# A change to a kernel

A Trainium2 kernel in raw Bass. Each change is traced through the code before it is run; then its result is given, and at the end why.

## The inputs

From the reference program:

~~~python
D_MODEL = 1024
BATCH = 1
SEQ = 512
DEPTH = 1
DEC_BATCH = 8
DEC_SEQ = 4
PAST_LEN = 2048
PAGE_SIZE = 128
DN_HEADS = 8
DN_HEAD_DIM = 128
DN_WIDTH = DN_HEADS * DN_HEAD_DIM
CONV_W = 4
DN_CONV_CH = 3 * DN_WIDTH
DN_CHUNK = 64
NSA_HEADS = 16
NSA_KV_HEADS = 2
NSA_GROUP = NSA_HEADS // NSA_KV_HEADS
NSA_HEAD_DIM = 64
NSA_WIDTH = NSA_HEADS * NSA_HEAD_DIM
NSA_KV_WIDTH = NSA_KV_HEADS * NSA_HEAD_DIM
CMP_BLOCK = 32
CMP_STRIDE = 16
CMP_RATIO = CMP_BLOCK // CMP_STRIDE
SLC_BLOCK = 64
N_SELECT = 16
WINDOW = 512
Q_BLOCK = 64
N_EXPERTS = 64
TOP_K = 6
N_GROUPS = 8
TOPK_GROUPS = 4
D_EXPERT = 256
D_SHARED = 256
ROUTED_SCALE = 2.5
MOE_BLOCK = 128
D_IN_PROJ = 4 * DN_WIDTH + 2 * DN_HEADS + NSA_WIDTH + 6 * NSA_KV_WIDTH + 3 * NSA_HEADS + 2 * D_MODEL
DEEPNORM_ALPHA = (2.0 * DEPTH) ** 0.25
DEEPNORM_BETA = (8.0 * DEPTH) ** -0.25
LN_EPS = 1e-5
RMS_EPS = 1e-6
NEG = -1e30
FORCE_BONUS = 1e6
F32 = jnp.float32
kernel_name = 'hybrid_gdn_nsa_moe_deepnorm_step'
~~~

The reference program's inputs, by name, type and shape:

~~~text
x_prompt: float32 [1, 512, 1024]
x_sample: float32 [8, 4, 1024]
cache_cmp_kv: float32 [1, 160, 128, 2, 2, 64]
cache_slc_kv: float32 [1, 160, 128, 2, 2, 64]
cache_win_kv: float32 [1, 8, 512, 2, 2, 64]
state_delta_S: float32 [1, 8, 8, 128, 128]
state_delta_conv: float32 [1, 8, 3, 3072]
page_table: int32 [8, 16]
w_in: float32 [1, 1024, 8000]
dn_conv_w: float32 [1, 4, 3072]
dn_A_log: float32 [1, 8]
dn_dt_bias: float32 [1, 8]
dn_norm_w: float32 [1, 128]
nsa_cmp_w1: float32 [1, 2, 2048, 64]
nsa_cmp_pos: float32 [1, 2, 32, 64]
nsa_cmp_w2: float32 [1, 2, 64, 64]
w_out: float32 [1, 1024, 1024]
ln1_g: float32 [1, 1024]
ln1_b: float32 [1, 1024]
w_router: float32 [1, 1024, 64]
b_router: float32 [1, 64]
w_exp_gate: float32 [1, 64, 1024, 256]
w_exp_up: float32 [1, 64, 1024, 256]
w_exp_down: float32 [1, 64, 256, 1024]
w_sh_gate: float32 [1, 1024, 256]
w_sh_up: float32 [1, 1024, 256]
w_sh_down: float32 [1, 256, 1024]
ln2_g: float32 [1, 1024]
ln2_b: float32 [1, 1024]
~~~

## The kernel

This version passes the check below. Parts that the changes do not touch are left out, as marked.

~~~python
from contextlib import ExitStack
import numpy as np
import concourse.bass as bass
from concourse import mybir
D = 1024
NP_TOK = 512
NB, NT = 8, 4
NS_TOK = NB * NT
NTOK = NP_TOK + NS_TOK
PAST, PAGE, NPOOL = 2048, 128, 160
NPG = PAST // PAGE
H, DH = 8, 128
CH = 3 * H * DH
QH, KVH, G, HD = 16, 2, 8, 64
# ... lines 15 to 17 left out
NEG = -1e30
P = 128
KD = D // P
NTILE = 5
HALF = NTOK // 2
# ... lines 23 to 27 left out
NCMP_P = 31
NCMP_S = 127
NBLK = 33
TOP_K = 6
# ... lines 32 to 41 stand in the diff
    c = {}
    c["ident"] = np.eye(P, dtype=f)
    c["tri"] = (i[:, None] <= i[None, :]).astype(f)
    s = np.arange(NS_TOK)
# ... lines 46 to 59 left out
    dist = i[:, None] - (m[None, :] - 384)
# ... lines 61 to 64 left out
    bias = -slope[None, None, :, None] * (tq[:, :, None, None] - c_end[None, None, None, :NCMP_P]).astype(f)
    bias = np.where(ok[:, :, None, :], bias, NEG)
    c["cmp_bias"] = bias.transpose(1, 0, 2, 3).reshape(P, 4 * QH * NCMP_P).astype(f)
    c["cmp_any"] = ok.any(-1).T.astype(f)
    row = np.arange(P)
# ... lines 70 to 84 left out
    c["forced"] = np.broadcast_to(np.where((blk == 0) | (blk >= NBLK - 2), 1e6, 0.0), (P, NBLK)).astype(f)
    c["group"] = (row[:, None] // 8 == row[None, :] // 8).astype(f)
    c["kv_rows"] = np.stack([rh == 0, rh == 1], 1).astype(f)
    gi = np.arange(8)
# ... lines 89 to 98 stand in the diff
    ACT = mybir.ActivationFunctionType
    AX = mybir.AxisListType
    ctx = ExitStack()
    with ctx:
        def sb(name, shape, dt=fp32):
            return ctx.enter_context(nc.sbuf_tensor(name, shape, dt))
        def sem(name):
            taken.append(nc.alloc_semaphore(name=f"{name}_{stage[0]}"))
            return taken[-1]
# ... lines 108 to 124 left out
        xT = sb("xT", [P, KD, NTOK])
        hT = sb("hT", [P, KD, NTOK])
        kvt = sb("kvt", [P, NTILE, KVW])
        ident = sb("ident", [P, P])
# ... lines 129 to 137 left out
        arena = sb("arena", [P, ARENA])
        psum = ctx.enter_context(nc.psum_tensor("bank", [P, 8 * 512], fp32))
        banks = [psum[:, i * 512:(i + 1) * 512] for i in range(8)]
# ... lines 141 to 153 left out
        b.at = ARENA - RING * D
        wh = [b(KD, P) for _ in range(RING)]
        b.at = 0
# ... lines 157 to 186 left out
        S = [b(P), b(P)]
        Sb = b(NB, P)
        Sn = b(NB, P)
        oT = b(NTOK)
        sgz = b(2, NTOK)
# ... lines 192 to 198 stand in the diff
        vc_s = q(NB, P)
        kcT_p = q(2, 32)
# ... lines 201 to 213 stand in the diff
        W2kd = q(2, P)
        gk = q(2 * NCMP_S)
# ... lines 216 to 242 stand in the diff
        Ss = q(PAST + NS_TOK)
        PTs = q(17, P)
# ... lines 245 to 252 left out
        sel = q(3, NBLK)
        kept = q(4, NBLK)
# ... lines 255 to 262 stand in the diff
        x1 = d(NTILE, D)
        lnw = d(4, D)
# ... lines 265 to 285 left out
        d.at = keep_d
# ... lines 287 to 298 left out
        d.at = keep_d
# ... lines 300 to 320 left out
        def tok(t):
            return (t * P, P if t < 4 else NS_TOK)
# ... lines 323 to 950 left out
        wh_in = [sem(f"wh_in{i}") for i in range(RING)]
# ... lines 952 to 954 left out
        att_in = sem("att_in")
# ... lines 956 to 958 left out
        prj_saved = sem("prj_saved")
# ... lines 960 to 970 left out
        gelu_done = sem("gelu_done")
        cmpo_banked = sem("cmpo_banked")
# ... lines 973 to 979 stand in the diff
        cs_max = sem("cs_max")
        cs_exp = sem("cs_exp")
# ... lines 982 to 998 stand in the diff
        qd_ready = sem("qd_ready")
# ... lines 1000 to 1020 left out
        of_banked = sem("of_banked")
        of_ready = sem("of_ready")
        page_in = [sem(f"page_in{i}") for i in range(GRING)]
# ... lines 1024 to 1026 left out
        def _(sp):
            w = io["w_in"][0].rearrange("(k p) n -> p k n", p=P)
            pages = io["page_table"].rearrange("(o b) p -> o (b p)", o=1)
            sp.dma_start(page_all[:, :], pages.to_broadcast([P, NB * NPG])).then_inc(ids_in, 16)
            sp.dma_start(page_ids[0:1, :], pages).then_inc(ids_in, 16)
            sp.dma_start(pair_row, io["pair_row"]).then_inc(ids_in, 16)
            for n in range(16):
                if n >= RING:
                    sp.wait_ge(prj_banked, n - RING + 1)
                c0 = COL_NQ + n * P if n < 8 else COL_MG + D + (n - 8) * P
                sp.dma_start(wh[n % RING], w[:, :, c0:c0 + P]).then_inc(wh_in[n % RING], 16)
            sp.dma_start(W1, io["nsa_cmp_w1"][0].rearrange("s (c q) e -> q s c e", q=P)).then_inc(w1_in, 16)
# ... lines 1039 to 1041 left out
            for kv in range(2):
                half = slice(kv * 64, kv * 64 + 64)
                sp.dma_start(W2k[half, half], w2[0]).then_inc(c2_in, 16)
                sp.dma_start(W2v[half, half], w2[1]).then_inc(c2_in, 16)
# ... lines 1046 to 1051 stand in the diff
                with sp.Fori(0, NPG) as i:
# ... lines 1053 to 1063 stand in the diff
                sp.dma_start(dst, io[name]).then_inc(dec_in, 16)
            sp.dma_start(new_bias_s, io["new_bias_s"].rearrange("p (a k) -> p a k", a=4)).then_inc(dec_in, 16)
# ... lines 1066 to 1090 left out
        def _(pe):
            mm, tr = nc.tensor.matmul, nc.tensor.transpose
            for n in range(16):
                blk = n
                pe.wait_ge(wh_in[blk % RING], 16 * (blk // RING + 1))
                if n >= 2:
                    pe.wait_ge(prj_saved, n - 1)
# ... lines 1098 to 1102 left out
            pe.wait_ge(prj_saved, 16)
# ... lines 1104 to 1127 left out
            def second(f):
                i, s = divmod(f, 2)
                pe.wait_ge(gelu_done, f + 2)
                pe.wait_ge(cmpo_saved, f + 1)
# ... lines 1132 to 1163 left out
            for f in range(8):
                pe.wait_ge(tp_saved_a, 4 * f + 4)
                pe.wait_ge(tp_saved_v, 4 * f + 4)
                for j in range(4):
# ... lines 1168 to 1170 left out
                        pe.wait_ge(gelu_done, max(f, 1))
                    hidden(f, j)
# ... lines 1173 to 1246 stand in the diff
            last.then_inc(qd_banked, 1)
            pe.wait_ge(qd_ready, 1)
# ... lines 1249 to 1252 left out
            for job, (pair, br) in enumerate(SAMPLE_JOBS):
                if br < 0:
# ... lines 1255 to 1261 left out
                    tr(banks[1][0:NCMP_S, 0:P], Ss[:, 0:NCMP_S], ident[:, :]).then_inc(ptd_banked, 1)
# ... lines 1263 to 1278 left out
                rows = slc_raw[pair % 2] if br == 0 else [win_raw[:, pair, 0:4], win_raw[:, pair, 4:8]]
                for g in range(2 * ntile // 4):
                    if ktg >= 2:
                        pe.wait_ge(ks_saved, ktg - 1)
                    b2, t0 = divmod(4 * g, ntile)
# ... lines 1284 to 1310 left out
                for b2 in range(2):
                    half = slice(64 * b2, 64 * b2 + 64)
                    for j in range(ntile):
                        mm(banks[6][half, 0:P], PTs[:, j, half], rows[b2][:, j, P:256], start=(j == 0), stop=False)
                    last = mm(banks[6][half, 0:P], PTs[0:NS_TOK, 16, half], kvt[0:NS_TOK, 4, (br + 1) * 256 + P:(br + 2) * 256],
# ... lines 1316 to 1340 stand in the diff
            actv(gt[:, 0:4], kvt[:, 0:4, 768:816], ACT.Tanh, scale=0.5)
            actv(gt[0:NS_TOK, 4], kvt[0:NS_TOK, 4, 768:816], ACT.Tanh, scale=0.5).then_inc(gt_tanh, 1)
            def turned(n):
# ... lines 1344 to 1347 left out
                src = psum[:, n % 2 * 1024:n % 2 * 1024 + 1024].rearrange("p (g b n) -> p g b n", b=2, n=P)
# ... lines 1349 to 1352 left out
            def second(f):
                i, s = divmod(f, 2)
                if s == 0:
                    sc.wait_ge(cmpo_banked, f + 2)
                    actv(kcT_s[:, 2 * i:2 * i + 2], banks[6][:, 0:2 * NCMP_S].rearrange("p (b n) -> p b n", b=2), ACT.Copy).then_inc(cmpo_saved, 1)
                else:
                    sc.wait_ge(cmpo_banked, f + 2)
                    actv(vc_s[0:NCMP_S, 2 * i:2 * i + 2], banks[7][0:NCMP_S, 0:2 * P].rearrange("p (b n) -> p b n", b=2), ACT.Copy).then_inc(cmpo_saved, 1)
            sc.wait_ge(own_banked, 1)
            for s in range(2):
                src = banks[4 + s].rearrange("p (n b) -> p n b", b=2)
# ... lines 1364 to 1381 left out
            actv(kcT_p[:, :, 0:NCMP_P], banks[6][:, 0:64].rearrange("p (k n) -> p k n", k=2)[:, :, 0:NCMP_P], ACT.Copy).then_inc(cmpo_saved, 1)
            actv(vc_p, banks[7][:, 0:P], ACT.Copy).then_inc(cmpo_saved, 1)
            for f in range(8):
# ... lines 1385 to 1391 left out
                    sc.wait_ge(cmpo_banked, f)
                actv((gk, gv)[f % 2], banks[4 + f % 2][:, 0:2 * NCMP_S], ACT.Gelu_apprx_tanh, bias=cbias[:, f % 2:f % 2 + 1]).then_inc(gelu_done, 1)
# ... lines 1394 to 1430 stand in the diff
            sc.wait_ge(dec_in, 16 * 8)
            ktg = 0
            ptd = 0
            for job, (pair, br) in enumerate(SAMPLE_JOBS):
                nk = (NCMP_S, PAST + NS_TOK, WIN + NS_TOK)[br + 1]
                if br >= 0:
                    ntile = (16, 4)[br]
                    for g in range(2 * ntile // 4):
                        sc.wait_ge(ks_banked, ktg + 1)
                        b2, c0 = divmod(4 * g, ntile)
                        actv(KTs[:, b2, c0 * P:c0 * P + 512], banks[4 + ktg % 2][:, :], ACT.Copy).then_inc(ks_saved, 1)
                        ktg += 1
                sc.wait_ge(sd_max, job + 1)
                actv(Ss[:, 0:nk], Ss[:, 0:nk], ACT.Exp, bias=sst[:, 1:2], accum_out=sst[:, 2:3]).then_inc(sd_sum, 1)
# ... lines 1445 to 1459 left out
        def _(pool):
# ... lines 1461 to 1469 left out
            for g in range(NGRP):
                if g >= GRING:
                    pool.wait_ge(tp_banked, 8 * ((g - GRING) // 16) + 5 + (g - GRING) % 16 // 4)
                pool.sem_inc(gather_turns, 1)
                nc.gpsimd.indirect_dma_start(out=ring[:, g % GRING], out_offset=None, in_=pair_pool,
# ... lines 1475 to 1487 stand in the diff
                step(nc.gpsimd.tensor_scalar(hbias[:, hd % 2], dist, -8.0 * SLOPES[hd], None, ALU.mult), hb_ready)
        @block.vector
        def _(dve):
# ... lines 1491 to 1493 left out
            for half in range(2):
                rows = slice(64 * half, 64 * half + 64)
                every = page_all[rows, :].rearrange("p (g e) -> p g e", e=2)[:, :, half]
# ... lines 1497 to 1501 left out
            for s in range(2):
                src = banks[4 + s].rearrange("p (n b) -> p n b", b=2)
# ... lines 1504 to 1506 left out
            def turned(n):
# ... lines 1508 to 1511 left out
                src = psum[:, n % 2 * 1024:n % 2 * 1024 + 1024].rearrange("p (g b n) -> p g b n", b=2, n=P)
# ... lines 1513 to 1519 left out
            step(V.tensor_scalar(mgB, mgB, 1.0, 0.5, ALU.add, ALU.mult))
            step(V.tensor_scalar(gt[:, 0:4], gt[:, 0:4], 1.0, 0.5, ALU.add, ALU.mult))
# ... lines 1522 to 1581 stand in the diff
                half = slice(kv * 64, kv * 64 + 64)
                last = V.tensor_copy(QD[half, :, kv * 32:kv * 32 + 32].rearrange("p b (t g) -> p b t g", g=G),
# ... lines 1584 to 1586 left out
            for job, (pair, br) in enumerate(SAMPLE_JOBS):
# ... lines 1588 to 1591 left out
                else:
                    bias = (slc_bias_s, win_bias_s)[br]
                    for c in range((4, 1)[br]):
                        cs = slice(c * 512, c * 512 + 512)
# ... lines 1596 to 1614 left out
                if br < 0:
# ... lines 1616 to 1620 left out
                    step(V.match_replace(sel[:, 1], sst[:, 8:16], sel[:, 2], -3e38))
                    step(V.tensor_scalar(kept[:, pair], sel[:, 1], -1e37, NEG, ALU.is_gt, ALU.mult), sel_ready)
            dve.wait_ge(odec_in, 16 * 24)
# ... lines 1624 to 1644 stand in the diff
        act_step = sem("act_step")
        pool_step = sem("pool_step")
# ... lines 1647 to 1672 left out
        def _(sp):
            sp.dma_start(x1[:, 0:4, :], io["x_prompt"][0].rearrange("(t p) d -> p t d", p=P)).then_inc(d_in, 16)
            sp.dma_start(x1[0:NS_TOK, 4, :], io["x_sample"].rearrange("b t d -> (b t) d")).then_inc(d_in, 16)
            for n, name in enumerate(("ln1_g", "ln1_b", "ln2_g", "ln2_b")):
                sp.dma_start(lnw[:, n], io[name].to_broadcast([P, D])).then_inc(d_in, 16)
            sp.dma_start(wr, io["w_router"][0].rearrange("(k p) n -> p k n", p=P)).then_inc(r_in, 16)
            sp.dma_start(brow, io["b_router"].to_broadcast([P, NE])).then_inc(r_in, 16)
# ... lines 1680 to 1685 left out
            for t in range(NTILE):
                t0, n = tok(t)
                sp.wait_ge(x1_ready, t + 1)
                sp.dma_start(x1_rows[t0:t0 + n], x1[0:n, t]).then_inc(x1_out, 16)
            sp.wait_ge(x1_out, 16 * NTILE)
        @block.tensor
        def _(pe):
            mm, tr = nc.tensor.matmul, nc.tensor.transpose
# ... lines 1694 to 2073 left out
        def for_each_expert(eng, expert, before=None):
# ... lines 2075 to 2236 left out
def kernel(**inputs):
# ... lines 2238 to 2240 left out
    arrays, io = {}, {}
    named = {n: np.ascontiguousarray(inputs[n]) for n in INS}
    named.update(shape_constants())
    for name, v in named.items():
        arrays[f"in_{name}"] = v
        io[name] = nc.dram_tensor(f"in_{name}", v.shape, mybir.dt.from_np(v.dtype), kind="ExternalInput").ap()
    for i, shape in enumerate(OUTS):
        io[f"out{i}"] = nc.dram_tensor(f"out_{i}", shape, mybir.dt.float32, kind="ExternalOutput").ap()
# ... lines 2249 to 2251 left out
~~~

## The check

Each version is built for the chip and then run in the instruction-level simulator with its race detector on. The run must end, and the outputs must be finite and agree with the reference within bounds. A version can fail by a data race, a semaphore race, a deadlock, NaN or inf, wrong values, a read of memory that it has not written, or a refusal by the build. The simulator fills memory that was never written with NaN and refuses most reads of bytes that still belong to an earlier tile.

## Change 1, to the kernel above

~~~diff
--- before.py
+++ after.py
@@ -32,10 +32,11 @@
 ROUTED_SCALE = 2.5
 ARENA = 37400
 RING = 6
-GRING = 24
+GRING = 20
 NGRP = NB * NPG // 2
 COL_QKV, COL_Z, COL_AB, COL_NQ, COL_KV, COL_NG, COL_MG = 0, 3072, 4096, 4112, 5136, 5904, 5952
 KVW = COL_MG - COL_KV
+SLOPES = [2.0 ** (-(j + 1) / 2.0) for j in range(QH)]
 def shape_constants():
     f = np.float32
     i = np.arange(P)
@@ -89,10 +90,22 @@
     t = np.arange(NTILE)[None, :] * P + i[:, None]
     c["tokens"] = np.stack([t + 1, t * TOP_K], 2).reshape(P, NTILE * 2).astype(f)
     c["pair_row"] = (i[:, None] % 64).astype(f)
+    sl = np.array(SLOPES, f)
+    aug = np.zeros((2, 4, 2, 2, 4, P), f)
+    for br in range(2):
+        for j in range(4):
+            aug[br, j, br, :, j] = 8.0
+    c["aug_rows"] = aug.reshape(8, 4 * NP_TOK)
+    tile = np.arange(4)
+    away = i[:, None, None, None, None] + 128 * (tile[None, :, None, None, None] - tile[None, None, None, None, :])
+    away = np.broadcast_to(away, (P, 4, QH, 2, 4))
+    c["aug_table"] = (-sl[None, None, :, None, None] * away.astype(f)).reshape(P, QH * 32).astype(f)
+    c["key_slope"] = (i[:, None].astype(f) * sl[None, :]).astype(f)
+    upper = np.where(i[:, None] <= i[None, :], 3e38, NEG)
+    c["tri_cap"] = np.concatenate([upper, upper], 1).astype(f)
     c["slots"] = np.broadcast_to(i, (P, P)).astype(f)
     c["before8"] = np.broadcast_to((gi[None, :] < gi[:, None]).reshape(1, 64), (P, 64)).astype(f)
     return c
-SLOPES = [2.0 ** (-(j + 1) / 2.0) for j in range(QH)]
 def build(nc, io):
     fp32 = mybir.dt.float32
     ALU = mybir.AluOpType
@@ -192,7 +205,7 @@
         cg = b(3, 27)
         assert b.at <= ARENA - RING * D, b.at
         q = Carve()
-        qT = q(8, NTOK)
+        qA = q(QH, NP_TOK)
         mgB = q(8, NTOK)
         gt = q(NTILE, QH * 3)
         kcT_s = q(NB, NCMP_S)
@@ -201,13 +214,9 @@
         vc_p = q(P)
         knT = q(2, NS_TOK)
         QD = q(NB, 64)
-        small = q(64)
+        qs = q(8, NS_TOK)
         low = q.at
-        otok = q(NTILE, D)
-        keep = q.at
         q.at = low
-        ring = q(GRING, 512)
-        W1 = q(2, 16, HD)
         pos_rows = q(2, P)
         W2k = q(P)
         W2v = q(P)
@@ -216,27 +225,42 @@
         gv = q(2 * NCMP_S)
         cbias = q(2)
         pair_row = q(1)
+        W1 = q(2, 16, HD)
+        ring = q(GRING, 512)
+        assert q.at <= ARENA - RING * D
         kvT_p = q(2, 2, 272)
         kvT = [q(2, PAST), xT.rearrange("p k n -> p (k n)")[:, 0:2 * PAST].rearrange("p (b n) -> p b n", b=2)]
+        tail = ARENA - 1300
+        assert q.at <= tail
+        q.at = tail
+        dist = q(NP_TOK)
+        aug_table = q(4, QH * 2, 4)
+        tri_cap = q(2, P)
+        key_slope = q(QH)
+        cmp_any = q(4)
         assert q.at <= ARENA, q.at
-        q.at = keep
-        dupK = q(4, 4, P)
-        KT = q(4, NP_TOK)
-        dist = q(NP_TOK)
+        q.at = low
+        KA = q(4, NP_TOK)
         hbias = q(2, NP_TOK)
+        PcT = q(4, NP_TOK)
+        aug = [q(4, P), q(4, P)]
+        neg_max = q(4, QH * 2)
+        sums = q(4, QH * 2)
+        lsum = q(4, QH * 2)
+        lgt = q(4, QH * 3)
+        cst = [q(QH), q(QH)]
         sc_p = [q(2, NP_TOK), q(2, NP_TOK)]
-        PT = [q(2, 4, P), q(2, 4, P)]
+        PTp = [q(2, 5 * 512)]
+        at = q.at
+        PTp.append(q(2, 5 * 512))
+        assert q.at <= tail, (q.at, tail)
+        q.at = at
         cmp_bias = q(4, QH, NCMP_P)
-        cmp_any = q(4)
-        sc_c = q(QH, 32)
-        PcT = q(4, P)
-        qd_rows = q(D)
-        cst = [q(QH), q(QH)]
-        ast = [q(8) for _ in range(4)]
-        assert q.at <= ARENA
-        q.at = keep
+        sc_c = q(2, QH, 32)
+        assert q.at <= at + 5 * 1024
+        q.at = low
         win_raw = q(4, 8, 256)
-        flat = [v.rearrange("p k n -> p (k n)") for v in (xT, qT)]
+        flat = [v.rearrange("p k n -> p (k n)") for v in (xT, qA)]
         slc_raw = [[v[:, 0:NPG * 256].rearrange("p (t c) -> p t c", c=256) for v in flat],
                    [win_raw[:, 2 * b2:2 * b2 + 2].rearrange("p a t c -> p (a t) c") for b2 in range(2)]]
         KTs = q(2, PAST)
@@ -255,8 +279,11 @@
         sst = q(32)
         orow = q(HD)
         imp = q(NBLK)
+        otok_s = q(D)
+        qdup = otok_s.rearrange("p (a b n) -> p a b n", a=2, b=4)
         assert q.at <= ARENA, q.at
         odec = slc_raw[1][0][:, 0:12, :].rearrange("p a b -> p (a b)")
+        STATS = [(0, 3), (3, 6), (6, 9), (9, 12), (12, 14), (14, 16)]
         SAMPLE_JOBS = [(pair, br) for pair in range(4) for br in (-1, 1)] + [(pair, 0) for pair in range(4)]
         d = Carve()
         d.at = KD * NTOK
@@ -973,7 +1000,7 @@
         cmpo_saved = sem("cmpo_saved")
         gt_tanh = sem("gt_tanh")
         gt_ready = sem("gt_ready")
-        dup_ready = sem("dup_ready")
+        early_in = sem("early_in")
         kt_banked = sem("kt_banked")
         kt_saved = sem("kt_saved")
         cs_banked = sem("cs_banked")
@@ -982,17 +1009,22 @@
         cs_ready = sem("cs_ready")
         pct_banked = sem("pct_banked")
         pct_saved = sem("pct_saved")
-        co_banked = sem("co_banked")
-        co_saved = sem("co_saved")
+        cs_zeroed = sem("cs_zeroed")
+        aug_zeroed = sem("aug_zeroed")
         hb_ready = sem("hb_ready")
+        gate_ready = sem("gate_ready")
         at_banked = sem("at_banked")
         at_max = sem("at_max")
         at_exp = sem("at_exp")
-        at_tr_banked = sem("at_tr_banked")
-        at_pt_saved = sem("at_pt_saved")
-        at_pt_saved_v = sem("at_pt_saved_v")
-        at_o_banked = sem("at_o_banked")
-        at_done = sem("at_done")
+        lsum_ready = sem("lsum_ready")
+        aug_ready = sem("aug_ready")
+        aug_banked = sem("aug_banked")
+        aug_saved = sem("aug_saved")
+        px_banked = sem("px_banked")
+        px_capped = sem("px_capped")
+        px_done = sem("px_done")
+        vals_banked = sem("vals_banked")
+        acc_used = sem("acc_used")
         qr_banked = sem("qr_banked")
         qr_saved = sem("qr_saved")
         qd_banked = sem("qd_banked")
@@ -1046,6 +1078,12 @@
                 for dup in range(2):
                     sp.dma_start(W2kd[half, kv, dup * 64:dup * 64 + 64], w2[0]).then_inc(c2_in, 16)
             sp.wait_ge(prj_banked, 16)
+            sp.wait_ge(prj_saved, 16)
+            sp.dma_start(dist, io["dist"]).then_inc(early_in, 16)
+            sp.dma_start(aug_table, io["aug_table"].rearrange("p (t a j) -> p t a j", t=4, j=4)).then_inc(early_in, 16)
+            sp.dma_start(tri_cap, io["tri_cap"].rearrange("p (a n) -> p a n", a=2)).then_inc(early_in, 16)
+            sp.dma_start(key_slope, io["key_slope"]).then_inc(early_in, 16)
+            sp.dma_start(cmp_any, io["cmp_any"]).then_inc(early_in, 16)
             sp.wait_ge(ids_in, 48)
             slc_pool = io["cache_slc_kv"][0].rearrange("n p s h d -> n p (s h d)")
             def selected_pages(pair, b2):
@@ -1053,11 +1091,10 @@
                     page = sp.value_load(page_ids[0:1, bass.ds(i + NPG * (2 * pair + b2), 1)], min_val=0, max_val=NPOOL - 1)
                     sp.dma_start(slc_raw[pair % 2][b2][:, bass.ds(i, 1), :], slc_pool[bass.ds(page, 1)].rearrange("o p c -> p o c")).then_inc(slc_in[pair % 2], 16)
             sp.wait_ge(cmpo_saved, 2 + 8)
+            sp.dma_start(KA[64:72], io["aug_rows"].rearrange("r (n m) -> r n m", n=4)).then_inc(att_in, 16)
+            sp.dma_start(cmp_bias, io["cmp_bias"].rearrange("p (t h c) -> p t h c", t=4, h=QH)).then_inc(att_in, 16)
             selected_pages(0, 0)
-            sp.dma_start(dist, io["dist"]).then_inc(att_in, 16)
-            sp.dma_start(cmp_bias, io["cmp_bias"].rearrange("p (t h c) -> p t h c", t=4, h=QH)).then_inc(att_in, 16)
-            sp.dma_start(cmp_any, io["cmp_any"]).then_inc(att_in, 16)
-            sp.wait_ge(at_done, 64)
+            sp.wait_ge(vals_banked, 8)
             sp.wait_ge(qd_ready, 1)
             for dst, name in ((slc_bias_s, "slc_bias_s"), (win_bias_s, "win_bias_s"), (cmp_bias_s, "cmp_bias_s"),
                               (cover[0:NCMP_S], "cover"), (forced, "forced"), (group, "group"), (kv_rows, "kv_rows")):
@@ -1173,74 +1210,123 @@
                     if j == 1 and f >= 1:
                         second(f - 1)
             second(7)
-            pe.wait_ge(dup_ready, 1)
             for n in range(4):
+                c0 = (n // 2 + 1) * 256 + n % 2 * 64
                 if n >= 2:
                     pe.wait_ge(kt_saved, n - 1)
                 for t in range(4):
-                    last = tr(banks[n % 2][:, t * P:t * P + P], dupK[:, n, t], ident[:, :])
+                    last = tr(banks[n % 2][0:64, t * P:t * P + P], kvt[:, t, c0:c0 + 64], ident[:, :])
                 last.then_inc(kt_banked, 1)
-            pe.wait_ge(kt_saved, 4)
-            for t in range(4):
-                if t >= 1:
-                    pe.wait_ge(co_saved, t)
+            def cmp_scores(t):
+                if t >= 2:
+                    pe.wait_ge(cs_max, 2)
+                if t == 3:
+                    pe.wait_ge(pct_saved, 3)
                 for hd in range(QH):
-                    half = slice(hd % 2 * 64, hd % 2 * 64 + 64)
-                    last = mm(banks[4 * (hd % 2)][:, hd // 2 * 32:hd // 2 * 32 + NCMP_P], qT[half, hd // 2, t * P:t * P + P],
-                              kcT_p[half, hd // 8, 0:NCMP_P], start=True, stop=True)
+                    last = mm(banks[(6, 7, 6, 6)[t]][:, hd * 32:hd * 32 + NCMP_P], qA[0:64, hd, t * P:t * P + P],
+                              kcT_p[0:64, hd // 8, 0:NCMP_P], start=True, stop=True)
                 last.then_inc(cs_banked, 1)
+            def cmp_turn(t):
                 pe.wait_ge(cs_ready, t + 1)
                 for j in range(4):
-                    last = tr(banks[1][:, j * P:j * P + P], sc_c[:, 4 * j:4 * j + 4, :].rearrange("p a b -> p (a b)"), ident[:, :])
+                    last = tr(banks[(4, 5, 6, 6)[t]][:, j * P:j * P + P], sc_c[:, t % 2, 4 * j:4 * j + 4, :].rearrange("p a b -> p (a b)"), ident[:, :])
                 last.then_inc(pct_banked, 1)
-                pe.wait_ge(pct_saved, t + 1)
-                for hd in range(QH):
-                    rows = slice(hd % 4 * 32, hd % 4 * 32 + 32)
-                    kv = hd // 8
-                    last = mm(banks[(2, 3, 5, 6)[hd % 4]][:, hd // 4 * 64:hd // 4 * 64 + 64], PcT[rows, hd // 4], vc_p[rows, kv * 64:kv * 64 + 64],
-                              start=True, stop=True)
-                last.then_inc(co_banked, 1)
-            pe.wait_ge(co_saved, 4)
-            def scores(i):
-                hd, t = divmod(i, 4)
+            def scores(hd, t):
+                if hd >= QH:
+                    return
+                i = 4 * hd + 3 - t
+                n = (t + 1) * P
                 if i >= 2:
                     pe.wait_ge(at_max, 2 * (i - 1))
-                half = slice(hd % 2 * 64, hd % 2 * 64 + 64)
+                if t == 3 and hd >= 4:
+                    pe.wait_ge(aug_saved, max([g[1] for g in STATS if g[0] <= hd - 4]))
                 for br in range(2):
-                    last = mm(banks[2 * (i % 2) + br][:, 0:(t + 1) * P], qT[half, hd // 2, t * P:t * P + P],
-                              KT[half, 2 * br + hd // 8, 0:(t + 1) * P], start=True, stop=True)
+                    out = banks[2 * (i % 2) + br][:, 0:n] if t >= 2 else banks[2 * (i % 2)][:, br * 256:br * 256 + n]
+                    last = mm(out, qA[0:64, hd, t * P:t * P + P], KA[0:64, 2 * br + hd // 8, 0:n], start=True, stop=True)
                 last.then_inc(at_banked, 1)
-            def values(i):
-                hd, t = divmod(i, 4)
-                pe.wait_ge(at_pt_saved, i + 1)
-                pe.wait_ge(at_pt_saved_v, i + 1)
-                if i >= 2:
-                    pe.wait_ge(at_done, i - 1)
-                for br in range(2):
-                    c0 = (br + 1) * 256 + P + hd // 8 * 64
-                    for k in range(t + 1):
-                        last = mm(banks[6 + i % 2][:, br * 64:br * 64 + 64], PT[i % 2][:, br, k], kvt[:, k, c0:c0 + 64],
-                                  start=(k == 0), stop=(k == t))
-                last.then_inc(at_o_banked, 1)
-            scores(0)
-            for i in range(64):
-                if i + 1 < 64:
-                    scores(i + 1)
-                if i >= 1:
-                    values(i - 1)
-                pe.wait_ge(at_exp, i + 1)
-                for br in range(2):
-                    for k in range(i % 4 + 1):
-                        last = tr(banks[4 + br][:, k * P:k * P + P], sc_p[i % 2][:, br, k * P:k * P + P], ident[:, :])
-                last.then_inc(at_tr_banked, 1)
-            values(63)
-            pe.wait_ge(at_done, 64)
+            def turn_stats(g):
+                pe.wait_ge(aug_ready, g + 1)
+                pe.wait_ge(at_max, 8 * min(STATS[g][0] + 3, QH - 1) + 2)
+                for t in range(4):
+                    last = tr(banks[1][:, t * P:t * P + P], aug[g % 2][:, t], ident[:, :])
+                last.then_inc(aug_banked, 1)
+            def keys_by_queries(hd, part):
+                x = 5 * hd + part
+                bank = banks[(4, 5, 7)[x % 3]]
+                if x >= 3:
+                    pe.wait_ge(px_done, x - 2)
+                else:
+                    pe.wait_ge(aug_saved, 3)
+                    pe.wait_ge(pct_saved, 2)
+                    pe.wait_ge(cs_max, 2)
+                if part == 0:
+                    pe.wait_ge(aug_saved, hd + 1)
+                br = part // 2
+                for out, b, j in ((bank[:, 0:256], 0, 2), (bank[:, 256:512], 1, 2)) if part == 4 else                         (((bank[:, 0:P], br, 3), (bank[:, P:512], br, 1)) if part % 2 else ((bank, br, 0),)):
+                    last = mm(out, KA[0:72, 2 * b + hd // 8, j * P:j * P + P], qA[0:72, hd, j * P:NP_TOK], start=True, stop=True)
+                last.then_inc(px_banked, 1)
+            def values(p, br):
+                if br == 0:
+                    pe.wait_ge(px_done, 10 * p + 10)
+                    pe.wait_ge(acc_used, p)
+                    if p == 0:
+                        pe.wait_ge(pct_saved, 4)
+                c0 = (br + 1) * 256 + P + p // 4 * 64
+                for j in range(4):
+                    o = (br * 1024, br * 1024 + 640, 2048 + br * 256, br * 1024 + 512)[j]
+                    for e in range(2):
+                        mm(banks[6][e * 64:e * 64 + 64, j * P:512], kvt[:, j, c0:c0 + 64], PTp[p % 2][:, e, o:o + 512 - j * P],
+                           start=(br == 0 and j == 0), stop=False)
+                if br == 1:
+                    for e in range(2):
+                        rows = slice((2 * p + e) % 4 * 32, (2 * p + e) % 4 * 32 + 32)
+                        last = mm(banks[6][e * 64:e * 64 + 64, :], vc_p[rows, p // 4 * 64:p // 4 * 64 + 64], PcT[rows, p // 2, :],
+                                  start=False, stop=True)
+                    last.then_inc(vals_banked, 1)
+            pe.wait_ge(kt_saved, 4)
+            pe.wait_ge(att_in, 16 * 2)
+            for t in range(2):
+                cmp_scores(t)
+            for hd in range(4):
+                for t in (3, 2, 1, 0):
+                    scores(hd, t)
+                if hd in (1, 2):
+                    cmp_turn(hd - 1)
+                if hd == 2:
+                    cmp_scores(2)
+            turn_stats(0)
+            for hd in range(QH):
+                keys_by_queries(hd, 0)
+                scores(hd + 4, 3)
+                if hd == 0:
+                    cmp_turn(2)
+                keys_by_queries(hd, 1)
+                scores(hd + 4, 2)
+                if hd == 0:
+                    cmp_scores(3)
+                keys_by_queries(hd, 2)
+                if hd >= 2 and hd % 2 == 0:
+                    values(hd // 2 - 1, 0)
+                keys_by_queries(hd, 3)
+                scores(hd + 4, 1)
+                scores(hd + 4, 0)
+                if hd == 1:
+                    cmp_turn(3)
+                keys_by_queries(hd, 4)
+                if hd >= 2 and hd % 2 == 0:
+                    values(hd // 2 - 1, 1)
+                for g in range(1, len(STATS)):
+                    if STATS[g][0] == hd + 1:
+                        turn_stats(g)
+            for br in range(2):
+                values(7, br)
+            pe.wait_ge(at_max, 2 * 64)
             for m in range(8):
-                last = tr(banks[m // 4][0:NS_TOK, m % 4 * P:m % 4 * P + P], qT[:, m, NP_TOK:], ident[:, :])
+                last = tr(banks[m // 4][0:NS_TOK, m % 4 * P:m % 4 * P + P], qs[:, m], ident[:, :])
             last.then_inc(qr_banked, 1)
             pe.wait_ge(qr_saved, 1)
             for g in range(G):
-                last = tr(banks[2][:, g * NS_TOK:(g + 1) * NS_TOK], dupK[0:NS_TOK, g // 4, g % 4], ident[0:NS_TOK, 0:NS_TOK])
+                last = tr(banks[2][:, g * NS_TOK:(g + 1) * NS_TOK], qdup[0:NS_TOK, g // 4, g % 4], ident[0:NS_TOK, 0:NS_TOK])
             for br in range(2):
                 last = tr(banks[3][:, br * NS_TOK:(br + 1) * NS_TOK], kvt[0:NS_TOK, 4, (br + 1) * 256:(br + 1) * 256 + P],
                           ident[0:NS_TOK, 0:NS_TOK])
@@ -1316,25 +1402,26 @@
                               start=False, stop=True)
                 last.then_inc(od_banked, 1)
             pe.wait_ge(odec_ready, 1)
-            for t in range(NTILE):
-                _, n = tok(t)
-                for half in range(2):
-                    i = 2 * t + half
-                    if i >= 2:
-                        pe.wait_ge(of_ready, i - 1)
-                    for k in range(4):
-                        last = tr(banks[i % 2][:, k * P:k * P + n], otok[0:n, t, (4 * half + k) * P:(4 * half + k + 1) * P],
-                                  ident[0:n, 0:n])
-                    last.then_inc(of_banked, 1)
+            for half in range(2):
+                for k in range(4):
+                    last = tr(banks[half][:, k * P:k * P + NS_TOK], otok_s[0:NS_TOK, (4 * half + k) * P:(4 * half + k + 1) * P],
+                              ident[0:NS_TOK, 0:NS_TOK])
+                last.then_inc(of_banked, 1)
         @block.scalar
         def _(sc):
             actv = nc.scalar.activation
             step = Steps(sc, act_step)
             for n in range(16):
                 sc.wait_ge(prj_banked, n + 1)
-                dst = qT[:, n] if n < 8 else mgB[:, n - 8]
-                for half in range(2):
-                    last = actv(dst[:, half * HALF:(half + 1) * HALF], banks[2 * (n % 2) + half][:, 0:HALF], ACT.Copy)
+                b0, b1 = banks[2 * (n % 2)], banks[2 * (n % 2) + 1]
+                if n < 8:
+                    for e in range(2):
+                        actv(qA[0:64, 2 * n + e, 0:HALF], b0[e * 64:e * 64 + 64, 0:HALF], ACT.Copy)
+                        actv(qA[0:64, 2 * n + e, HALF:], b1[e * 64:e * 64 + 64, 0:NP_TOK - HALF], ACT.Copy)
+                    last = actv(qs[:, n], b1[:, NP_TOK - HALF:HALF], ACT.Copy)
+                else:
+                    for half in range(2):
+                        last = actv(mgB[:, n - 8, half * HALF:(half + 1) * HALF], banks[2 * (n % 2) + half][:, 0:HALF], ACT.Copy)
                 last.then_inc(prj_saved, 1)
             sc.wait_ge(prj_saved, 16)
             actv(mgB, mgB, ACT.Tanh, scale=0.5)
@@ -1394,37 +1481,72 @@
             second(7)
             for n in range(4):
                 sc.wait_ge(kt_banked, n + 1)
-                actv(KT[:, n], banks[n % 2][:, :], ACT.Copy).then_inc(kt_saved, 1)
-            for t in range(4):
+                actv(KA[0:64, n], banks[n % 2][0:64, :], ACT.Copy).then_inc(kt_saved, 1)
+            def cmp_exp(t):
                 sc.wait_ge(cs_max, t + 1)
-                actv(sc_c[:, :, 0:NCMP_P], sc_c[:, :, 0:NCMP_P], ACT.Exp).then_inc(cs_exp, 1)
+                actv(sc_c[:, t % 2, :, 0:NCMP_P], sc_c[:, t % 2, :, 0:NCMP_P], ACT.Exp).then_inc(cs_exp, 1)
+            def cmp_turned(t):
                 sc.wait_ge(pct_banked, t + 1)
-                actv(PcT, banks[1][:, :].rearrange("p (j n) -> p j n", j=4), ACT.Copy).then_inc(pct_saved, 1)
-                sc.wait_ge(co_banked, t + 1)
-                for j in range(4):
-                    last = actv(otok[:, t].rearrange("p (a j d) -> p j a d", j=4, d=HD)[:, j],
-                                banks[(2, 3, 5, 6)[j]][:, 0:256].rearrange("p (a d) -> p a d", d=HD), ACT.Copy)
-                last.then_inc(co_saved, 1)
-            def exps(i):
-                n = (i % 4 + 1) * P
+                actv(PcT[:, :, t * P:t * P + P], banks[(4, 5, 6, 6)[t]].rearrange("p (j n) -> p j n", j=4), ACT.Copy).then_inc(pct_saved, 1)
+            def exps(hd, t):
+                if hd >= QH:
+                    return
+                i = 4 * hd + 3 - t
+                n = (t + 1) * P
                 sc.wait_ge(at_max, 2 * (i + 1))
                 for br in range(2):
-                    last = actv(sc_p[i % 2][:, br, 0:n], sc_p[i % 2][:, br, 0:n], ACT.Exp, scale=-1.0, bias=ast[i % 4][:, br:br + 1],
-                                accum_out=ast[i % 4][:, 4 + br:5 + br])
+                    c = hd * 2 + br
+                    last = actv(sc_p[i % 2][:, br, 0:n], sc_p[i % 2][:, br, 0:n], ACT.Exp, scale=-1.0, bias=neg_max[:, t, c:c + 1],
+                                accum_out=sums[:, t, c:c + 1])
                 last.then_inc(at_exp, 1)
-            exps(0)
-            for i in range(64):
-                sc.wait_ge(at_tr_banked, i + 1)
-                if i >= 2:
-                    sc.wait_ge(at_o_banked, i - 1)
-                n = i % 4 + 1
-                actv(PT[i % 2][:, 0, 0:n], banks[4][:, 0:n * P].rearrange("p (k n) -> p k n", n=P), ACT.Copy).then_inc(at_pt_saved, 1)
-                if i + 1 < 64:
-                    exps(i + 1)
+            def logs(g):
+                h0, h1 = STATS[g]
+                sc.wait_ge(at_exp, 4 * h1)
+                if g == 0:
+                    sc.wait_ge(gate_ready, 1)
+                    actv(lgt, lgt, ACT.Ln)
+                actv(lsum[:, :, 2 * h0:2 * h1], sums[:, :, 2 * h0:2 * h1], ACT.Ln).then_inc(lsum_ready, 1)
+            def weights(hd, part):
+                x = 5 * hd + part
+                sc.wait_ge(px_capped, x + 1)
+                if part == 0 and hd >= 4 and hd % 2 == 0:
+                    sc.wait_ge(vals_banked, hd // 2 - 1)
+                actv(PTp[hd // 2 % 2][:, hd % 2, part * 512:part * 512 + 512], banks[(4, 5, 7)[x % 3]], ACT.Exp,
+                     scale=0.125, bias=key_slope[:, hd:hd + 1]).then_inc(px_done, 1)
+            cmp_exp(0)
+            cmp_exp(1)
+            for hd in range(4):
+                for t in (3, 2, 1, 0):
+                    exps(hd, t)
+                if hd in (1, 2):
+                    cmp_turned(hd - 1)
+                if hd == 2:
+                    logs(0)
+            cmp_exp(2)
+            sc.wait_ge(early_in, 16 * 5)
+            for hd in range(QH):
+                weights(hd, 0)
+                exps(hd + 4, 3)
+                if hd == 0:
+                    cmp_turned(2)
+                weights(hd, 1)
+                exps(hd + 4, 2)
+                weights(hd, 2)
+                if hd == 0:
+                    cmp_exp(3)
+                weights(hd, 3)
+                exps(hd + 4, 1)
+                exps(hd + 4, 0)
+                if hd == 1:
+                    cmp_turned(3)
+                weights(hd, 4)
+                for g in range(1, len(STATS)):
+                    if STATS[g][1] == hd + 5:
+                        logs(g)
             sc.wait_ge(qr_banked, 1)
             for half in range(2):
                 src = banks[half][0:NS_TOK, :].rearrange("p (g d) -> p g d", g=G)
-                last = actv(dupK[0:NS_TOK, 0:2].rearrange("p a b c -> p (a b) c")[:, :, half * 64:half * 64 + 64], src, ACT.Copy)
+                last = actv(qdup[0:NS_TOK].rearrange("p a b c -> p (a b) c")[:, :, half * 64:half * 64 + 64], src, ACT.Copy)
             last.then_inc(qr_saved, 1)
             sc.wait_ge(qd_banked, 1)
             actv(knT, banks[3][:, 0:2 * NS_TOK].rearrange("p (b n) -> p b n", b=2), ACT.Copy).then_inc(kn_saved, 1)
@@ -1475,13 +1597,10 @@
                                              in_offset=bass.IndirectOffsetOnAxis(ap=pair_ids[:, g:g + 1], axis=0),
                                              bounds_check=NPOOL * 64 - 1, oob_is_err=False).then_inc(page_in[g % GRING], 16)
             pool.wait_ge(cmpo_saved, 2 + 8)
-            for br in range(2):
-                for kv in range(2):
-                    c0 = (br + 1) * 256 + kv * 64
-                    for half in range(2):
-                        step(nc.gpsimd.tensor_copy(dupK[:, 2 * br + kv, :, half * 64:half * 64 + 64], kvt[:, 0:4, c0:c0 + 64]))
-            step(nc.gpsimd.memset(sc_c, 0.0), dup_ready)
-            pool.wait_ge(att_in, 16 * 3)
+            nc.gpsimd.memset(sc_c, 0.0).then_inc(cs_zeroed, 1)
+            for g in range(2):
+                nc.gpsimd.memset(aug[g], 0.0).then_inc(aug_zeroed, 1)
+            pool.wait_ge(early_in, 16 * 5)
             for hd in range(QH):
                 if hd >= 2:
                     pool.wait_ge(at_max, 8 * (hd - 1))
@@ -1522,60 +1641,117 @@
             step(V.tensor_scalar(gt[0:NS_TOK, 4], gt[0:NS_TOK, 4], 1.0, 0.5, ALU.add, ALU.mult), gt_ready)
             for n in range(4, 32):
                 turned(n)
-            dve.wait_ge(dup_ready, 1)
-            dve.wait_ge(att_in, 16 * 3)
             g4 = gt.rearrange("p t (h b) -> p t h b", b=3)
-            for t in range(4):
-                live = sc_c[:, :, 0:NCMP_P]
-                wide = lambda v: v.rearrange("p (h o) -> p h o", o=1).to_broadcast([P, QH, NCMP_P])
+            dve.wait_ge(cmpo_saved, 2 + 8)
+            dve.wait_ge(early_in, 16 * 5)
+            dve.wait_ge(cs_zeroed, 1)
+            dve.wait_ge(att_in, 16 * 2)
+            step(V.tensor_scalar(lgt, gt[:, 0:4], 1e-38, None, ALU.max), gate_ready)
+            wide = lambda v: v.rearrange("p (h o) -> p h o", o=1).to_broadcast([P, QH, NCMP_P])
+            def cmp_max(t):
+                live = sc_c[:, t % 2, :, 0:NCMP_P]
                 dve.wait_ge(cs_banked, t + 1)
-                if t >= 1:
-                    dve.wait_ge(pct_banked, t)
-                for odd in range(2):
-                    step(V.scalar_tensor_tensor(live.rearrange("p (h o) c -> p o h c", o=2)[:, odd],
-                                                banks[4 * odd][:, 0:256].rearrange("p (h c) -> p h c", c=32)[:, :, 0:NCMP_P], 0.125,
-                                                cmp_bias[:, t].rearrange("p (h o) c -> p o h c", o=2)[:, odd], ALU.mult, ALU.add))
-                step(V.tensor_reduce(cst[0], live, AX.X, ALU.max))
-                step(V.tensor_tensor(live, live, wide(cst[0]), ALU.subtract), cs_max)
+                if t >= 2:
+                    dve.wait_ge(pct_banked, t - 1)
+                step(V.scalar_tensor_tensor(live, banks[(6, 7, 6, 6)[t]].rearrange("p (h c) -> p h c", c=32)[:, :, 0:NCMP_P], 0.125,
+                                            cmp_bias[:, t], ALU.mult, ALU.add))
+                step(V.tensor_reduce(cst[t % 2], live, AX.X, ALU.max))
+                step(V.tensor_tensor(live, live, wide(cst[t % 2]), ALU.subtract), cs_max)
+            def cmp_share(t):
+                live, c = sc_c[:, t % 2, :, 0:NCMP_P], cst[t % 2]
                 dve.wait_ge(cs_exp, t + 1)
-                step(V.tensor_reduce(cst[0], live, AX.X, ALU.add))
-                step(V.reciprocal(cst[0], cst[0]))
-                step(V.tensor_scalar(cst[0], cst[0], cmp_any[:, t:t + 1], None, ALU.mult))
-                step(V.tensor_tensor(cst[0], cst[0], g4[:, t, :, 0], ALU.mult))
-                step(V.tensor_tensor(live, live, wide(cst[0]), ALU.mult), cs_ready)
-            dve.wait_ge(co_saved, 4)
-            def maxima(i):
-                hd, t = divmod(i, 4)
+                step(V.tensor_reduce(c, live, AX.X, ALU.add))
+                step(V.reciprocal(c, c))
+                step(V.scalar_tensor_tensor(c, c, cmp_any[:, t:t + 1], g4[:, t, :, 0], ALU.mult, ALU.mult))
+                step(V.tensor_tensor(live, live, wide(c), ALU.mult), cs_ready)
+            def maxima(hd, t):
+                if hd >= QH:
+                    return
+                i = 4 * hd + 3 - t
                 n = (t + 1) * P
                 dve.wait_ge(at_banked, i + 1)
                 dve.wait_ge(hb_ready, hd + 1)
                 if i >= 2:
-                    dve.wait_ge(at_tr_banked, i - 1)
+                    dve.wait_ge(at_exp, i - 1)
                 for br in range(2):
-                    V.tensor_tensor_reduce(out=sc_p[i % 2][:, br, 0:n], in0=banks[2 * (i % 2) + br][:, 0:n],
+                    src = banks[2 * (i % 2) + br][:, 0:n] if t >= 2 else banks[2 * (i % 2)][:, br * 256:br * 256 + n]
+                    c = hd * 2 + br
+                    V.tensor_tensor_reduce(out=sc_p[i % 2][:, br, 0:n], in0=src,
                                            in1=hbias[:, hd % 2, NP_TOK - n:], scale=-0.125, scalar=3e38, op0=ALU.add, op1=ALU.min,
-                                           accum_out=ast[i % 4][:, br:br + 1]).then_inc(at_max, 1)
-            def combine(i):
-                hd, t = divmod(i, 4)
-                a = ast[i % 4]
-                dst = otok[:, t, hd * 64:hd * 64 + 64]
-                dve.wait_ge(at_o_banked, i + 1)
-                step(V.reciprocal(a[:, 6:8], a[:, 4:6]))
-                step(V.tensor_tensor(a[:, 6:8], a[:, 6:8], g4[:, t, hd, 1:3], ALU.mult))
-                step(V.scalar_tensor_tensor(dst, banks[6 + i % 2][:, 0:64], a[:, 6:7], dst, ALU.mult, ALU.add))
-                step(V.scalar_tensor_tensor(dst, banks[6 + i % 2][:, 64:128], a[:, 7:8], dst, ALU.mult, ALU.add), at_done)
-            maxima(0)
-            for i in range(64):
-                if i + 1 < 64:
-                    maxima(i + 1)
-                dve.wait_ge(at_tr_banked, i + 1)
-                if i >= 2:
-                    dve.wait_ge(at_o_banked, i - 1)
-                n = i % 4 + 1
-                V.tensor_copy(PT[i % 2][:, 1, 0:n], banks[5][:, 0:n * P].rearrange("p (k n) -> p k n", n=P)).then_inc(at_pt_saved_v, 1)
-                if i >= 1:
-                    combine(i - 1)
-            combine(63)
+                                           accum_out=neg_max[:, t, c:c + 1]).then_inc(at_max, 1)
+            def stats(g):
+                h0, h1 = STATS[g]
+                dve.wait_ge(lsum_ready, g + 1)
+                if g == 0:
+                    dve.wait_ge(aug_zeroed, 2)
+                    for t in range(4):
+                        every = aug_table[:, t].rearrange("p (h b) j -> p h b j", b=2)
+                        lg = lgt[:, t].rearrange("p (h b o) -> p h b o", b=3, o=1)[:, :, 1:3].to_broadcast([P, QH, 2, 4])
+                        last = V.tensor_tensor(every, every, lg, ALU.add)
+                    step(last)
+                elif g >= 2:
+                    dve.wait_ge(aug_banked, g - 1)
+                cs = slice(h0 * 2, h1 * 2)
+                step(V.tensor_tensor(lsum[:, :, cs], neg_max[:, :, cs], lsum[:, :, cs], ALU.subtract))
+                for t in range(4):
+                    dst = aug[g % 2][:, t, 0:(h1 - h0) * 32].rearrange("p (s n) -> p s n", n=32)[:, :, 0:8].rearrange("p s (b j) -> p s b j", j=4)
+                    log = lsum[:, t, cs].rearrange("p (s b o) -> p s b o", b=2, o=1).to_broadcast([P, h1 - h0, 2, 4])
+                    last = V.tensor_tensor(dst, log, aug_table[:, t, cs].rearrange("p (s b) j -> p s b j", b=2), ALU.add)
+                last.then_inc(aug_ready, 1)
+            def stats_turned(g):
+                dve.wait_ge(aug_banked, g + 1)
+                for hd in range(*STATS[g]):
+                    r = (hd - STATS[g][0]) * 32
+                    V.tensor_copy(qA[64:72, hd], banks[1][r:r + 8, :]).then_inc(aug_saved, 1)
+            def cap(hd, part):
+                x = 5 * hd + part
+                dve.wait_ge(px_banked, x + 1)
+                bank = banks[(4, 5, 7)[x % 3]]
+                if part == 4:
+                    diag, limit = bank.rearrange("p (b n) -> p b n", b=2)[:, :, 0:P], tri_cap
+                else:
+                    diag, limit = (bank[:, 0:2 * P].rearrange("p (b n) -> p b n", b=2), tri_cap) if part % 2 else (bank[:, 0:P], tri_cap[:, 0])
+                V.tensor_tensor(diag, diag, limit, ALU.min).then_inc(px_capped, 1)
+            def merge(p):
+                dve.wait_ge(vals_banked, p + 1)
+                step(V.tensor_tensor(mgB[:, p, 0:NP_TOK], banks[6], mgB[:, p, 0:NP_TOK], ALU.mult), acc_used)
+                V.tensor_tensor(hT[:, p, 0:NP_TOK], hT[:, p, 0:NP_TOK], mgB[:, p, 0:NP_TOK], ALU.add)
+            cmp_max(0)
+            cmp_max(1)
+            for hd in range(4):
+                for t in (3, 2, 1, 0):
+                    maxima(hd, t)
+                if hd in (0, 1):
+                    cmp_share(hd)
+                if hd == 3:
+                    stats(0)
+            cmp_max(2)
+            stats_turned(0)
+            for hd in range(QH):
+                for g in range(1, len(STATS)):
+                    if STATS[g][0] == hd:
+                        stats_turned(g)
+                cap(hd, 0)
+                maxima(hd + 4, 3)
+                if hd == 0:
+                    cmp_share(2)
+                for g in range(1, len(STATS)):
+                    if STATS[g][1] == hd + 4:
+                        stats(g)
+                cap(hd, 1)
+                maxima(hd + 4, 2)
+                if hd == 0:
+                    cmp_max(3)
+                cap(hd, 2)
+                cap(hd, 3)
+                maxima(hd + 4, 1)
+                maxima(hd + 4, 0)
+                if hd == 0:
+                    cmp_share(3)
+                cap(hd, 4)
+                if hd >= 2 and hd % 2 == 0:
+                    merge(hd // 2 - 1)
+            merge(7)
             dve.wait_ge(qd_banked, 1)
             dve.wait_ge(q_zeroed, 2)
             for kv in range(2):
@@ -1624,21 +1800,18 @@
             n = NS_TOK
             od = [odec[0:n, br * D:(br + 1) * D].rearrange("p (h d) -> p h d", d=HD) for br in range(3)]
             og = [g4[0:n, 4, :, br:br + 1].to_broadcast([n, QH, HD]) for br in range(3)]
-            o4 = otok[0:n, 4].rearrange("p (h d) -> p h d", d=HD)
+            o4 = otok_s[0:n].rearrange("p (h d) -> p h d", d=HD)
             step(V.tensor_tensor(o4, od[0], og[0], ALU.mult))
             step(V.tensor_tensor(od[1], od[1], og[1], ALU.mult))
             step(V.tensor_tensor(od[2], od[2], og[2], ALU.mult))
             step(V.tensor_tensor(o4, o4, od[1], ALU.add))
             step(V.tensor_tensor(o4, o4, od[2], ALU.add), odec_ready)
-            for t in range(NTILE):
-                t0, n = tok(t)
-                for half in range(2):
-                    i = 2 * t + half
-                    ks = slice(4 * half, 4 * half + 4)
-                    dve.wait_ge(of_banked, i + 1)
-                    step(V.tensor_tensor(mgB[:, ks, t0:t0 + n], banks[i % 2][:, :].rearrange("p (k n) -> p k n", k=4)[:, :, 0:n],
-                                         mgB[:, ks, t0:t0 + n], ALU.mult))
-                    step(V.tensor_tensor(hT[:, ks, t0:t0 + n], hT[:, ks, t0:t0 + n], mgB[:, ks, t0:t0 + n], ALU.add), of_ready)
+            for half in range(2):
+                ks = slice(4 * half, 4 * half + 4)
+                dve.wait_ge(of_banked, half + 1)
+                step(V.tensor_tensor(mgB[:, ks, NP_TOK:], banks[half].rearrange("p (k n) -> p k n", k=4)[:, :, 0:NS_TOK],
+                                     mgB[:, ks, NP_TOK:], ALU.mult))
+                step(V.tensor_tensor(hT[:, ks, NP_TOK:], hT[:, ks, NP_TOK:], mgB[:, ks, NP_TOK:], ALU.add), of_ready)
         block_ctx.close()
         end_block()
         dve_step = sem("dve_step")
~~~

### Trace

1. Hunks in order.
- Constants: `GRING` 24→20, `SLOPES` moved above its users. New inputs `aug_rows`, `aug_table`, `key_slope`, `tri_cap`.
- Carve: `qA` (16×512) and `qs` replace `qT`. `otok`, `dupK`, `KT`, `PT` go. `KA`, `PTp`, `aug`, `neg_max`, `sums`, `lsum`, `lgt` come, with a tail at ARENA-1300. `otok_s`/`qdup` for the sample part.
- Semaphores: about twenty swapped.
- SP: five `early_in` loads, two `att_in` loads, and `vals_banked` 8 replaces `at_done`.
- PE: key-major scores `keys_by_queries` on banks 4, 5, 7; accumulation in bank 6; statistics turned in bank 1.
- ACT: `logs`, `weights`. Pool: memsets. DVE: `stats`, `cap`, `merge`.

2. Space, in words per partition. 8192+4352+240+1016+1024+64+128+64+512+256 gives low=15848. Then pos_rows to pair_row reach 17127, `W1` 19175, `ring` 29415 (limit 37400-6144=31256). `kvT_p` ends at 30503 and `kvT[0]` at 34599; tail=36100. The tail is 512+512+256+16+4=1300, so it ends at exactly 37400. Attention: `KA` 17896, hbias 18920, PcT 20968, aug 21992, statistics 22376, lgt 22568, cst 22600, sc_p 24648, PTp[0] 29768, PTp[1] 34888. `cmp_bias`+`sc_c` use 3008 of 5120. In the sample carve, low plus 1024 (16872) is below the old keep (11816+5120=16936). Every assert holds.

3. Do the tail loads hit live `wh`? SP waits `prj_banked` 16 and `prj_saved` 16 first. Closed. Loads of `KA[64:72]` and `cmp_bias`, and the Pool memsets, wait `cmpo_saved` 10, after which ring, W1 and kvT have no readers. ACT writes `KA[0:64]` after its own `second(7)`, which waited for the PE.

4. Projection copies: HALF=272, so `qA` takes 272 + 240 columns and `qs` takes `b1[:, 240:272]`, 32 columns. All bytes of `qA[0:64]` are written.

5. Are the augmented rows right? Row br*4+j of `KA` is 8 for branch br, key tile j. `qA[64:72]` holds, at b*4+j, neg_max - ln(sum) + ln(gate) - slope*(q - 128j). After `scale=0.125` and `key_slope` the exponent is score - max - ln(sum) + ln(gate) - slope*(q-k). That is the gated softmax. Future keys: `tri_cap` is NEG where key > query; parts 0 and 2 cap columns 0:128, odd parts 0:256 (tiles 3 and 1), part 4 the first 128 of each 256. Exp gives 0. Only queries ≥ j*P are computed. The 1e-38 floor is below the normal range, but matters only for a sigmoid rounding to zero, and ordinary gates do not.

6. `values` offsets: j=0 at br*1024; j=1 at 640 or 1664 (512+128, 1536+128); j=2 at 2048+256br; j=3 at 512 or 1536. These match the five parts. `start` is true only at br 0, j 0, which covers all 512 columns for each e. As the Trainium skill's PSUM page states, the clearing is per bank and quadrant, so e=1 does not disturb e=0.

7. Row tiles: the last two matmuls of a pair read K=32 rows, for example 0:32 and 32:64, into bank 6. Can they collide? Outputs are partitions 0:64 and 64:128. The skill's PSUM page measured the collision between row tiles in one bank × quadrant; these quadrants are disjoint. It also quotes a stricter vendor sentence about the whole bank, so some risk stays.

8. Bank 1: even i with t=3 alone uses it. `turn_stats(0)` waits `at_max` 26, which is i=12 (head 3, t=3). `scores(4,3)` waits `aug_saved` 3. `turn_stats(1)` waits 50 (i=24, head 6), and `scores(7,3)` waits `aug_saved` 6. g=4 and g=5 wait 122 (head 15). Closed each time.

9. Banks 4, 5, 7: x<3 waits `pct_saved` 2 and `cs_max` 2; x≥3 waits `px_done` x-2, the exp of x-3. Bank 6: cmp 0; cmp 2 after `cs_max` 2; turn 2 after `cs_ready` 3; cmp 3 after `pct_saved` 3; turn 3 after `cs_ready` 4; values after `pct_saved` 4, later ones after `acc_used` p. Ordered.

10. Deadlock, start. PE `cmp_turn(0)` after head 1 needs `cs_ready` 1, which DVE gives after head 0; that needs `at_exp` 2, which ACT reaches without the turn. ACT `logs(0)` needs `at_exp` 12, its own earlier work, and `gate_ready`. DVE i=14 needs `at_exp` 13, after `logs(0)`. `stats(0)`, `turn_stats(0)`, `stats_turned(0)` then follow. In hd 0, `cmp_turn(2)` needs `cmp_share(2)`, which needs `cs_exp` 3, issued before ACT's loop. `cmp_max(3)` needs `cmp_scores(3)`, which needs `cmp_turned(2)`; ACT issues that before `weights(0,1)`. No cycle.

11. Middle: group 1. `logs(1)` ends ACT's hd 1 (`at_exp` 24, heads 0–5 done). `stats(1)` is in DVE's hd 2, the turn ends PE's hd 2, and the copy starts DVE's hd 3. `values(0,1)` precedes that turn and `merge(0)` needs only it. Last: group 5 logs at hd 11 (`at_exp` 64), stats hd 12, turn hd 13, copy hd 14. `aug[g%2]` reuse waits `aug_banked` g-1. Closed.

12. PTp reuse: `weights(4,0)` waits `vals_banked` 1. PTp[1] lies over `cmp_bias` and `sc_c`; its first write, `weights(2,0)`, follows `cmp_turned(3)` on ACT, hence `pct_banked` 4, hence all their readers. `sc_p` reuse waits `at_exp` i-1.

13. Sample part: pages go into `qA` after `vals_banked` 8, when every `qA` matmul has finished. `qs` sits below low and stays. `qdup` is written after `qr_banked`, behind the values; its former users (dist, `aug_table`) are finished through `at_max`, `px_capped` and PE order. Both `of_banked` waits are met (1, 2).

14. `merge`: `step(V.tensor_tensor(mgB...), acc_used)` and then hT reads `mgB` on the same DVE. Does `step` with a signal also wait? The skill's Vector page says its drain does not protect such a read. The body of `Steps` is left out; the name and its other uses suggest it waits. Not decided by printed lines. Ring indexing on PE is left out too; 20 is a multiple of 4, and the Pool release formula does not depend on GRING.

15. Operands: copies from bank 1 start at rows 0, 32, 64 and land at 64; DVE takes at most one PSUM input; Pool touches SBUF only; each matmul stays within 512 columns. Legal.

16. No printed line gives a failure. The riskiest access is PTp[1] over `cmp_bias`/`sc_c`, closed by `sc.wait_ge(pct_banked, t + 1)` at t=3. Residual doubts are a race in `merge` and the row tiles sharing bank 6. A pass is forecast.

Verdict before the run: it passes the check (chance of passing: 73 in 100).

### Result

The version passed the check. It also gave the right result on a Trainium2 chip.

## Why change 1 passed

A near version failed with a data race:

~~~text
RaceCondition: Single-core race (core 0)
WRITE(arena) without proper synchronization with prior op WRITE(arena) which is Activation instruction #661, but this WRITE is only synchronized with Activation instructions through #655.
Prior Instruction I-8339 : ACT Activation wait:S[px_capped_1]>=11 out=[dt.float32@arena_set+27720:[[37400, 128], [1, 512]]] in=[dt.float32@bank_set+2560:[[4096, 128], [1, 512]], dt.float32@arena_set+35881:[[37400, 128], [1, 1]], 0.125, 0] func=ActivationFunctionType.Exp  update:S[px_done_1]++1
[cut]
~~~

From that version to this one:

~~~diff
--- before.py
+++ after.py
@@ -231,4 +231,7 @@
         kvT_p = q(2, 2, 272)
         kvT = [q(2, PAST), xT.rearrange("p k n -> p (k n)")[:, 0:2 * PAST].rearrange("p (b n) -> p b n", b=2)]
+        tail = ARENA - 1300
+        assert q.at <= tail
+        q.at = tail
         dist = q(NP_TOK)
         aug_table = q(4, QH * 2, 4)
@@ -247,10 +250,10 @@
         lgt = q(4, QH * 3)
         cst = [q(QH), q(QH)]
+        sc_p = [q(2, NP_TOK), q(2, NP_TOK)]
         PTp = [q(2, 5 * 512)]
         at = q.at
         PTp.append(q(2, 5 * 512))
-        assert q.at <= ARENA - 1833, q.at
+        assert q.at <= tail, (q.at, tail)
         q.at = at
-        sc_p = [q(2, NP_TOK), q(2, NP_TOK)]
         cmp_bias = q(4, QH, NCMP_P)
         sc_c = q(2, QH, 32)
~~~

The place most easily broken is `PTp[1]`, the second weights buffer. In the near version `q.at = at` preceded `sc_p`, so `sc_p`, `cmp_bias` and `sc_c` all lay over it. The last two are dead by `weights(2, 0)`: ACT has run `cmp_turned(3)`, which waits `sc.wait_ge(pct_banked, t + 1)`. `sc_p` is not; `maxima` and `exps` use it up to head 15.

The message fits: `px_capped` 11 is x=10, head 2 part 0, bank 10 % 3 = 1 → bank 5 (2560 = 5 × 512). Word 27720 is 22600 + 5120, start of both `PTp[1]` and `sc_p[0]` there. The other write is `maxima(6, 3)` on DVE (i=24), which writes `sc_p[0]`; its `dve.wait_ge(at_exp, i - 1)` reaches only `exps(5, 1)`. In the printed ACT order six instructions follow that exp, up to and including `weights(2, 0)`: two in `exps(5, 0)`, then `cmp_turned(3)`, `weights(1, 4)`, `logs(1)` and `weights(2, 0)`. That is the message's distance from #655 to #661.

Now `sc_p` is carved before `PTp`, at 22600 to 24648, and `PTp[1]` at 29768 to 34888. That end would overrun tables starting at 34599, so `tail = ARENA - 1300` puts them at 36100.

The deciding rule, from code and message: two buffers may share arena words only if every use of one is ordered before or after each write of the other.

The trace in hindsight. Step 12, on step 2's addresses, decided it: `sc_p` ends at 24648, apart from `PTp`, and step 12 closes the one overlap left. Step 2's sums recount.

Step 14 is false in "the Pool release formula does not depend on GRING": the printed wait subtracts `GRING` twice, `8 * ((g - GRING) // 16) + 5 + (g - GRING) % 16 // 4`, so its first wait (value 5) moves from g=24 to g=20.

Step 14 also rested on the left-out body of `Steps` and left-out PE ring indexing. The pass settles the `merge` doubt for the simulator's race detector. For step 7's row tiles in bank 6, the chip result shows no wrong values in its run.

To carry over. When a re-carved arena lays a new buffer over older ones, list every old buffer beneath it and find the wait that orders its last use before the new buffer's first write; a wait for one tenant does not cover another still cycling.
